# A change to a kernel

A Trainium2 kernel in raw Bass. Each change is traced through the code before it is run; then its result is given, and at the end why.

## The inputs

From the reference program:

~~~python
D_MODEL = 1024
BATCH = 1
SEQ = 512
DEPTH = 2
N_MIXERS = 2
N_CONV = (DEPTH + 1) // 2
N_ATTN = DEPTH // 2
CONV_WIDTH = 31
N_HEADS = 8
HEAD_DIM = D_MODEL // (2 * N_HEADS)
V_DIM = 2 * HEAD_DIM
Q_BLOCK = 128
NUM_BUCKETS = 32
MAX_EXACT = NUM_BUCKETS // 2
MAX_DISTANCE = 128
D_FF = int(math.ceil(8 * D_MODEL / 3 / 256) * 256)
PLE_DIM = 256
EPS = 1e-6
CHUNK = 64
A_HEADS = 8
A_HEAD_DIM = 64
A_WIDTH = A_HEADS * A_HEAD_DIM
IDX_HEADS = 8
IDX_DIM = 64
TOPK_MAX = 256
B_WIDTH = 512
B_GROUPS = 8
SHORT_CONV = 3
C_WIDTH = 512
POOL_WINDOWS = (2, 4, 8, 16)
C_GROUPS = len(POOL_WINDOWS)
C_GROUP_DIM = C_WIDTH // C_GROUPS
D_HEADS = 8
D_NOPE = 64
D_ROPE = 32
D_V = 64
Q_LORA = 384
KV_LORA = 256
ROPE_BASE = 10000.0
D_FF_2 = 2816
FFN_CONV = 3
LN_EPS = 1e-5
RMS_EPS = 1e-6
DN_ALPHA = (2 * DEPTH) ** 0.25
DN_BETA = (8 * DEPTH) ** -0.25
NEG = -1e30
EVEN_IN = sum(EVEN_SIZES)
EVEN_OUT = A_WIDTH + B_WIDTH
ODD_SIZES = (C_WIDTH, Q_LORA, KV_LORA, D_ROPE)
N_ODD = DEPTH // 2
def setup_inputs(seed=0):
    out = dict(first_inputs(seed))
    for name, value in second_inputs(seed + 1).items():
        if name != "x":
            out[name + "_2"] = value
    return out
def setup_inputs(seed=0):
    import zlib
    import numpy as np
    out = dict(_drawn_inputs(seed))
    spreads = {}
    factors = {'attn_lambda_k2': 2.992,
     'ple_norm_g': 3.713,
     'ada_b_2': 3.18,
     'ln_mix_g_2': 3.728,
     'ln_mix_b_2': 3.979,
     'ln_ffn_g_2': 3.982,
     'ln_ffn_b_2': 4.013,
     'q_norm_g_2': 8.0,
     'w_uq_2': 4.317,
     'kv_norm_g_2': 8.0}
    for name, (base, spread) in spreads.items():
        noise = np.random.default_rng([zlib.crc32(name.encode()), seed]).standard_normal(out[name].shape)
        drawn = base * np.exp(spread * noise) if base else spread * noise
        out[name] = __import__('jax').numpy.asarray(drawn.astype(out[name].dtype))
    for name, factor in factors.items():
        out[name] = (out[name] * factor).astype(out[name].dtype)
    return out
~~~

## The kernel

This version passes the check below. Parts that the changes do not touch are left out, as marked.

~~~python
import math
from contextlib import ExitStack
import concourse.bass as bass
import numpy as np
from concourse import mybir
F32 = mybir.dt.float32
F32R = mybir.dt.float32r
ALU = mybir.AluOpType
ACT = mybir.ActivationFunctionType
AX = mybir.AxisListType
P = 128
S = 512
D = 1024
DC = D // P
NB = S // P
FF = 2816
FC = FF // P
HC = FC // 2
# ... lines 19 to 35 left out
BANKS = 4
# ... lines 37 to 60 left out
def plan_slots():
    stages, loads, tiles_after, split_no, width = {}, [], [], [], []
    tiles = splits = 0
    def stage(name, slots, tiles_of_slot, transfers=1):
        nonlocal tiles, splits
        stages[name] = (len(loads), slots, tiles)
        for j in range(slots):
# ... lines 68 to 72 left out
            down = name.startswith("down")
            width.append(HC * P if down else DC * 160 if (name, j) == ("o_in", 4) else WIDTHS.get(name, SLOT))
    def ffn(n):
        for part in "ab":
# ... lines 77 to 106 left out
class Step:
    def __init__(self, first, counter=None, unroll=0):
        self.first, self.counter, self.unroll = first, counter, unroll
    def at(self, f):
        if self.counter is None:
            return f(self.first)
        return f(self.first) + self.counter * (f(self.first + self.unroll) - f(self.first))
def run_steps(engine, n, body, unroll=4, peel=0, tail=0):
    for j in range(min(peel, n)):
        body(Step(j))
    turns = (n - peel - tail) // unroll
    if turns > 1:
        with engine.Fori(0, turns) as i:
            for s in range(unroll):
                body(Step(peel + s, i, unroll))
    else:
        turns = 0
    for j in range(peel + turns * unroll, n):
        body(Step(j))
# ... lines 126 to 128 left out
    def next(self, sem, n=1):
        self.seen[sem.name] = self.seen.get(sem.name, 0) + n
        return self.seen[sem.name]
    def take(self, sem, n):
        return self.next(sem, n) - n
class Chain:
    def __init__(self, engine, sem):
        self.engine, self.sem = engine, sem
        self.base = self.local = 0
        self.per, self.step_base = 0, 0
    def begin(self, per):
        self.base += self.local
        self.local, self.per = 0, per
# ... lines 142 to 153 left out
def build(nc, a, out):
    stages, landed_due, tiles_after, split_no, slot_width = plan_slots()
    n_slots = len(slot_width)
    with ExitStack() as ctx:
# ... lines 158 to 164 left out
        def sem(name):
            return ctx.enter_context(nc.semaphore(name))
# ... lines 167 to 170 left out
        u_hi, u_lo = sb("u_hi", DC * S, F32R), sb("u_lo", DC * S, F32R)
# ... lines 172 to 177 left out
        p_sb, p_lo, p_hi = region(4 * S, ("p_sb", 0, 4 * S, F32), ("p_lo", 0, 2 * S, F32R), ("p_hi", 2 * S, 2 * S, F32R))
        mod = sb("mod", 96)
        small = sb("small", 64)
        ps = ctx.enter_context(nc.psum_tensor("ps", [P, 8, S], F32))
        bias_rows = nc.dram_tensor("bias_rows", [HEADS, 640], F32).ap()
        def chunk(t, c, n=1):
            return t[:, c * S:(c + n) * S]
        def pcol(name, i=0):
            at = PARAM_AT[name] + i
            return par[:, at:at + 1]
# ... lines 188 to 201 left out
        eps_rms, eps_ln = con[:, CONST_AT["eps"]:CONST_AT["eps"] + 1], con[:, CONST_AT["eps"] + 1:CONST_AT["eps"] + 2]
        sq = [chunk(tmp, 0), chunk(tmp, 1)]
        sum1, sum2 = chunk(tmp, 2), chunk(tmp, 3)
        rinv = [chunk(tmp, 4), chunk(tmp, 5)]
        act_tmp = [chunk(tmp, 6), chunk(tmp, 7)]
# ... lines 207 to 270 left out
        p_landed = sem("p_landed")
# ... lines 272 to 275 left out
        tile_done = sem("tile_done")
        tile_used = sem("tile_used")
        h_ready = sem("h_ready")
        squared = sem("squared")
        summed = sem("summed")
        stat_done = sem("stat_done")
# ... lines 282 to 288 left out
        rinv_done = sem("rinv_done")
        t_ready = sem("t_ready")
        hi_done = sem("hi_done")
        x_ready = sem("x_ready")
        w_rounded = sem("w_rounded")
        w_ready = sem("w_ready")
        p_rounded, p_ready = sem("p_rounded"), sem("p_ready")
# ... lines 296 to 302 left out
        pe_taps_used = sem("pe_taps_used")
        xn_ready = sem("xn_ready")
        act_done = sem("act_done")
        ada_used = sem("ada_used")
        ada_summed = sem("ada_summed")
# ... lines 308 to 313 stand in the diff
        bias_in = sem("bias_in")
        bias_mm = sem("bias_mm")
        bias_sb = sem("bias_sb")
        lam_in = sem("lam_in")
# ... lines 318 to 323 left out
        scaled = sem("scaled")
# ... lines 325 to 346 left out
        def _(sp):
# ... lines 348 to 354 left out
            def load(name, sources, unroll=4):
                k0, slots, _ = stages[name]
                def body(st):
                    s = (k0 + st.first) % RING
                    if k0 + st.first >= RING:
                        sp.wait_ge(tile_done, st.at(lambda j: tiles_after[k0 + j - RING]))
                    for dst, src in sources(st, raw[s]):
                        sp.dma_start(dst, src).then_inc(landed[s], 16)
# ... lines 363 to 379 left out
            def ffn(i, gate, up, dn, at_b=0):
                for z, part in enumerate("ab"):
                    first = z * HC * P
                    load(f"up{i}{part}", pair(gate, up, first, at_b + first))
                    load(f"down{i}{part}", plain(dn[first:first + HC * P], 0, HC, P))
            load("pw1", pair(a["conv_w_pw1"], a["conv_w_pw1"], 0, D))
# ... lines 386 to 393 stand in the diff
            load("wo", plain(a["attn_w_o"]))
            sp.wait_ge(bias_stored, 16)
            sp.wait_ge(mod_ready, n.next(mod_ready))
            for hd in range(HEADS):
                if hd >= 2:
                    sp.wait_ge(scores_ready, 2 * NB * (hd - 1))
                sp.dma_start(bias_tab[hd % 2], bass.AP(bias_rows.tensor, hd * 640, [[1, P], [1, S]])).then_inc(bias_landed[hd % 2], 16)
            sp.wait_ge(tile_done, stages["wo"][2] + 1)
            sp.dma_start(p_sb[:, 0:2 * S].rearrange("p (c n) -> p c n", c=2), a["p_t"][1].rearrange("(c p) n -> p c n", p=P)).then_inc(p_landed, 16)
# ... lines 403 to 412 left out
            sp.wait_ge(mod_ready, n.next(mod_ready))
            sp.dma_start(slopes, a["late"][:, 0:HEADS * P]).then_inc(tables_landed, 16)
# ... lines 415 to 419 left out
            sp.wait_ge(tile_done, stages["e_out"][2] + 1)
            sp.dma_start(rope_tab, a["late"][:, HEADS * P:]).then_inc(tables_landed, 16)
# ... lines 422 to 432 left out
            for c in range(DC):
                sp.wait_ge(h_out, c + 1)
                sp.dma_start(out[c * P:(c + 1) * P], chunk(h, c)).then_inc(out_stored, 16)
            sp.wait_ge(out_stored, 16 * DC)
        @block.tensor
        def _(pe):
            n = Tally()
            pe.sem_inc(tile_used, BANKS)
# ... lines 441 to 450 left out
            def open_tile(t0, st, per, i):
                t = lambda j: t0 + per * j + i
                pe.wait_ge(tile_used, st.at(lambda j: t(j) + 1))
# ... lines 454 to 460 left out
            def xu(k):
                return chunk(u_hi, k), chunk(u_lo, k)
            def plain_cols(w, i, k):
                return halves(w, lambda t: t[:, k * 256 + i * P:k * 256 + (i + 1) * P])
# ... lines 465 to 471 stand in the diff
                    w = slot_of(name, st)
                    for i in range(2):
                        bank = open_tile(t0, st, 2, i)
                        for k in range(kc[i]):
                            mm = product(bank, cols(w, i, k), x[i](k), k == 0, k == kc[i] - 1)
                        mm.then_inc(tile_done, 1)
                    if behind:
                        behind(st.first)
                if not wait:
# ... lines 481 to 486 stand in the diff
                        banks = [open_tile(t0, Step(0), 2, i) for i in range(2)]
                    for i in range(2):
                        if k < kc[i]:
                            mm = product(banks[i], cols(w, i, k), x[i](k), k == order[0], k == (order[-1] if kc[i] == DC else kc[i] - 1))
                            if k == order[-1]:
                                mm.then_inc(tile_done, 1 if kc[1] == DC else 2)
# ... lines 493 to 505 left out
            def stage_down(name):
                t0 = stages[name][2]
                x0 = n.take(x_ready, HC)
                def body(st):
                    w = slot_of(name, st)
                    bank = open_tile(t0, st, 1, 0)
                    for k in range(HC):
                        if k in (0, HC - 1):
                            pe.wait_ge(x_ready, x0 + (HC - 1 if k == 0 else HC))
                        mm = product(bank, halves(w, lambda t: t[:, k * P:(k + 1) * P]),
                                     (chunk(act_hi, k), chunk(act_lo, k)), k == 0, k == HC - 1)
                    mm.then_inc(tile_done, 1)
                run_steps(pe, DC, body, 4)
            def rms_stat(adds=9):
                n.take(squared, DC)
                pe.wait_ge(summed, n.next(summed, adds))
                pe.matmul(ps[:, 4], ones, sum2, start=True, stop=True).then_inc(stat_done, 1)
# ... lines 523 to 534 left out
            def values(name):
                t0 = stages[name][2]
                def body(st):
                    w = slot_of(name, st)
                    for i in range(2):
                        bank = open_tile(t0, st, 2, i)
                        for b in range(2):
                            for k in range(DC):
                                mm = product(bank[:, b * 256:(b + 1) * 256],
                                             halves(xu(k), lambda t: t[:, tok(2 * i + b)]),
                                             halves(w, lambda t: t[:, k * 256:(k + 1) * 256]), k == 0, k == DC - 1)
                        mm.then_inc(tile_done, 1)
                run_steps(pe, stages[name][1], body, 4)
            def attention(kind):
                spec = ATT[kind]
                G, C = spec["heads"], spec["comps"]
# ... lines 551 to 607 left out
                def stat(g):
                    pe.wait_ge(squared, n.next(squared))
                    if g > 0:
                        pe.wait_ge(ln_done, n.next(ln_done))
                    pe.matmul(ps[:, 3], ones, sq[g % 2], start=True, stop=True).then_inc(stat_done, 1)
# ... lines 613 to 640 left out
                for t in range(PE_TAPS[c]):
                    mm = pe.matmul(ps[:, 4 + c % 2], tap_diag(c, t), conv_in[c % 3][:, t:t + S], start=t == 0, stop=t == PE_TAPS[c] - 1)
                mm.then_inc(pe_taps_done, 1)
            stage_gemm("pw1", behind=lambda c: pe_taps(c - 1) if c else None)
            pe_taps(DC - 1)
# ... lines 646 to 659 stand in the diff
                rms_stat()
                mod_vector(1)
                def head_sums(j):
                    for t in (2 * j, 2 * j + 1):
                        pe.wait_ge(squared, n.next(squared))
                        if t >= 2:
                            pe.wait_ge(ln_done, n.next(ln_done))
                        pe.matmul(ps[:, 4 + t % 2], ones64, sq[t % 2], start=True, stop=True).then_inc(stat_done, 1)
# ... lines 668 to 680 left out
            mm.then_inc(tile_done, 1)
# ... lines 682 to 684 left out
            mm.then_inc(tile_done, 1)
# ... lines 686 to 783 left out
        def _(dve):
# ... lines 785 to 787 left out
            def read_tile(st, f):
                dve.wait_ge(tile_done, st.at(lambda j: f(j) + 1))
                return ps[:, f(st.first) % BANKS]
# ... lines 791 to 797 left out
            def sums_add(st, base, src, ln):
                s0, q0 = base
                if ln:
                    dve.wait_ge(summed, st.at(lambda j: s0 + 2 + 2 * j))
                    dve.tensor_tensor(sum1, sum1, src, ALU.add).then_inc(summed, 1)
                dve.wait_ge(squared, st.at(lambda j: q0 + j + 1))
                if not ln:
                    dve.wait_ge(summed, st.at(lambda j: s0 + 1 + j))
                dve.tensor_tensor(sum2, sum2, sq[st.first % 2], ALU.add).then_inc(summed, 1)
# ... lines 807 to 811 left out
            def rms_apply(gain, gain_at):
                i0, x0 = n.take(hi_done, DC), n.take(x_ready, DC)
                n.take(t_ready, DC)
                dve.wait_ge(rinv_done, n.next(rinv_done))
                for c in range(DC + 1):
                    if c < DC:
                        if c >= 2 or x0:
                            dve.wait_ge(x_ready, x0 + max(c - 1, 0))
                        dve.scalar_tensor_tensor(sq[c % 2], chunk(h, c), pcol(gain, gain_at + c), rinv[0],
                                                 ALU.mult, ALU.mult).then_inc(t_ready, 1)
                    if c >= 1:
                        low_u(c - 1, i0 + c)
            def ln_apply(src, gain, gain_at, last=False):
                mean, var = sum1, sum2
                i0 = n.take(hi_done, 0 if last else DC)
# ... lines 827 to 832 left out
                dve.wait_ge(rinv_done, n.next(rinv_done))
                for c in range(DC + 1):
                    if c < DC:
                        t = act_tmp[c % 2]
                        if c >= 2:
                            if last:
                                dve.wait_ge(h_out, c - 1)
                            else:
                                dve.wait_ge(hi_done, i0 + c - 1)
                        link(dve.tensor_tensor(t, chunk(src, c), mean, ALU.subtract))
                        dve.scalar_tensor_tensor(t, t, pcol(gain, gain_at + c), rinv[0],
# ... lines 844 to 854 stand in the diff
                    hc = chunk_at(h, st, lambda j: j)
                    if ln:
                        g = mod[:, gate + st.first:gate + st.first + 1] if st.counter is None else \
                            mod[:, bass.ds(st.at(lambda j: gate + j), 1)]
                        if first:
                            t = act_tmp[st.first % 2]
                            link(dve.tensor_scalar(t, bank, g, None, ALU.mult))
                            dve.scalar_tensor_tensor(hc, hc, DN_ALPHA, t, ALU.mult, ALU.add).then_inc(tile_used, 1)
                        else:
                            dve.scalar_tensor_tensor(hc, bank, g, hc, ALU.mult, ALU.add).then_inc(tile_used, 1)
                        if sums:
                            dve.wait_ge(tile_used, st.at(lambda j: BANKS + t0 + j + 1))
# ... lines 867 to 877 stand in the diff
                s = first % 4
                if st.counter is None:
                    acc = arena[:, first // 4 * D:(first // 4 + 1) * D]
                else:
                    acc = arena[:, bass.ds(st.at(lambda j: (jj(j) - s) // 4 * D), D)]
                for kk in range(2):
                    dve.wait_ge(ada_landed[kk], st.at(lambda j: 16 * (layer * 24 + jj(j) + 1)))
                    by = cond[:, 2 * s + kk:2 * s + kk + 1]
                    if s == 0 and kk == 0:
                        link(dve.tensor_scalar(acc, ada_slot[kk], by, None, ALU.mult))
                    else:
                        link(dve.scalar_tensor_tensor(acc, ada_slot[kk], by, acc, ALU.mult, ALU.add))
                    dve.sem_inc(ada_used, 1)
            def up_stage(i, part):
                t0 = stages[f"up{i}{part}"][2]
# ... lines 893 to 900 stand in the diff
                    dve.wait_ge(x_ready, st.at(lambda j: x0 + j))
                    dve.tensor_tensor(t, act_tmp[st.first % 2], bank, ALU.mult).then_inc(t_ready, 1)
# ... lines 903 to 909 stand in the diff
                if part == "b":
                    link.begin(0)
                    for j in (HC, HC + 1):
                        ada_step(i, Step(j), jj)
                    dve.sem_inc(ada_summed, 1)
            def up_conv_stage(i, layer, part):
                t0 = stages[f"up{i}{part}"][2]
                a0, i0, x0 = n.take(act_done, 3 * HC), n.take(hi_done, HC), n.take(x_ready, HC)
                n.take(t_ready, HC)
                z = 0 if part == "a" else HC
                def body(st):
                    link.step(st)
                    par_ = st.first % 2
                    tiles = [(act_tmp[par_], z), (rinv[par_], FC + z)]
                    banks = [read_tile(st, lambda j: t0 + 2 * j), read_tile(st, lambda j: t0 + 2 * j + 1)]
                    dve.wait_ge(act_done, st.at(lambda j: a0 + 3 * j + 2))
                    for back in (1, 2):
                        for (y, at), bank in zip(tiles, banks):
                            spare = 0 if back == 2 and y is tiles[1][0] else 1
                            tap = pcol_at("ffn_conv_w", st, lambda j: layer * 132 + (at + j) * 3 + 2 - back)
                            link(dve.scalar_tensor_tensor(y[:, back:], bank[:, 0:S - back], tap, y[:, back:], ALU.mult, ALU.add), spare)
                    dve.sem_inc(h_ready, 1)
                    dve.sem_inc(tile_used, 2)
                    dve.wait_ge(act_done, st.at(lambda j: a0 + 3 * j + 3))
                    dve.wait_ge(x_ready, st.at(lambda j: x0 + j))
                    dve.tensor_tensor(sq[par_], act_tmp[par_], rinv[par_], ALU.mult).then_inc(t_ready, 1)
                    low(sq[par_], chunk_at(act_hi, st, lambda j: j), chunk_at(act_lo, st, lambda j: j), st.at(lambda j: i0 + j + 1))
                link.begin(4)
                run_steps(dve, HC, body, 4)
                link.end(HC)
# ... lines 940 to 950 stand in the diff
                    link(dve.tensor_tensor(t, t, bank, ALU.mult))
                    hc = chunk_at(h, st, lambda j: j)
                    dve.tensor_tensor(hc, hc, t, ALU.add).then_inc(tile_used, 2)
                    if sums:
                        sums_add(st, base, hc, False)
                run_steps(dve, DC, body, 4)
                link.end(DC)
            def mod_stage(layer):
                link.begin(0)
                dve.wait_ge(mod_done, n.next(mod_done))
                m = mod[:, layer * 48:(layer + 1) * 48]
                at = PARAM_AT["ada_b"] + layer * 48
                link(dve.tensor_tensor(m, ps[:, 6, 0:48], par[:, at:at + 48], ALU.add))
                link(dve.tensor_scalar(m[:, 8:24], m[:, 8:24], 1.0, None, ALU.add))
                link(dve.tensor_scalar(m[:, 32:48], m[:, 32:48], 1.0, None, ALU.add))
                dve.sem_inc(mod_ready, 1)
            def attention(kind):
# ... lines 968 to 970 left out
                o0, s0 = n.take(o_done, G), n.take(scaled, 4 * G)
                n.take(squared, G if norm else 0)
                i0, x0 = [n.take(s_, G if norm else G // 2) for s_ in (hi_done, x_ready)]
                n.take(t_ready, G if norm else 0)
                out0 = 4 if kind == "mla" else 0
                def reciprocals(g):
                    dve.wait_ge(exp_done, e0 + (g + 1) * 4 * C)
                    if g > 0:
                        dve.wait_ge(scaled, s0 + 4 * g)
# ... lines 980 to 985 left out
                def mix(g):
                    for b in range(NB):
                        dve.wait_ge(scaled, s0 + 4 * g + b + 1)
                        dve.scalar_tensor_tensor(probs(kind, g, 0, b), probs(kind, g, 1, b), rowinv[:, 4 + b:5 + b],
                                                 probs(kind, g, 0, b), ALU.mult, ALU.add).then_inc(mixed, 1)
# ... lines 991 to 1045 left out
            base = sums_begin(False)
# ... lines 1047 to 1057 left out
            a0 = n.take(act_done, DC)
            base = sums_begin(True)
# ... lines 1060 to 1099 left out
            for c in range(DC):
                if c + 1 < DC:
                    conv_gate(c + 1)
                if c:
                    sums_add(Step(c - 1), base, chunk(conv_out, c - 1), True)
                conv_taps(c)
# ... lines 1106 to 1122 stand in the diff
                rms_apply("attn_norm_g", 0)
                mod_stage(0)
                n.take(squared, 2 * DC)
                t0 = stages["qk"][2]
                for j in range(9):
                    if j < 8:
                        for t in (2 * j, 2 * j + 1):
                            dve.tensor_copy(chunk(act, t), one_tile(t0 + t)).then_inc(tile_used, 1)
                    if j >= 1:
                        for t in (2 * j - 2, 2 * j - 1):
                            dve.wait_ge(rinv_done, n.next(rinv_done))
                            dve.scalar_tensor_tensor(chunk(act, t), chunk(act, t), pcol("q_norm_g" if t < 8 else "k_norm_g"),
                                                     rinv[t % 2], ALU.mult, ALU.mult).then_inc(qk_normed, 1)
                t0 = stages["v"][2]
                vv = v_sb[:].rearrange("p (b n) -> p b n", b=NB)
                for t in range(8):
# ... lines 1139 to 1145 stand in the diff
                low_u(c, i0 + c + 1)
            mod_stage(1)
            t0 = stages["e_index"][2]
            for t in range(5):
                link(dve.tensor_copy(chunk(act, E_QI + t), one_tile(t0 + t)))
                dve.sem_inc(tile_used, 1)
            link(dve.tensor_copy(index_raw, one_tile(t0 + 5)))
            dve.sem_inc(tile_used, 1)
# ... lines 1154 to 1205 left out
            a0 = n.take(act_done, 4)
# ... lines 1207 to 1224 left out
            i0, _ = n.take(hi_done, 4), n.take(x_ready, 4)
# ... lines 1226 to 1297 left out
            i0, x0 = n.take(hi_done, 4), n.take(x_ready, 4)
# ... lines 1299 to 1322 left out
        def _(pool):
            inverses = [0]
            def low_halves(name, first, last):
                k0 = stages[name][0]
                def body(st):
                    j = first + st.first
                    at = lambda x: k0 + first + x
                    r, width = (k0 + j) % RING, slot_width[k0 + j]
                    pool.wait_ge(w_rounded, st.at(lambda x: split_no[at(x)]))
                    pool.tensor_tensor(w_lo[r][:, 0:width], raw[r][:, 0:width], w_hi[(k0 + j) % HI_RING][:, 0:width].bitcast(F32),
                                       ALU.subtract).then_inc(w_ready, 1)
# ... lines 1334 to 1373 left out
        def _(sc):
            n = Tally()
            link = Chain(sc, a_chain)
            def tile_ready(st, f):
                sc.wait_ge(tile_done, st.at(lambda j: f(j) + 1))
                return ps[:, f(st.first) % BANKS]
            def squares(wait, src, ln, loop=True):
                s0 = n.take(summed, 18 if ln else 9)
                def body(st):
                    wait(st)
                    if loop or st.first >= 2:
                        sc.wait_ge(summed, st.at(lambda j: s0 + (2 * j if ln else j)))
                    sc.activation(sq[st.first % 2], chunk_at(src, st, lambda j: j), ACT.Square).then_inc(squared, 1)
                if loop:
                    run_steps(sc, DC, body, 4)
                else:
                    for c in range(DC):
                        body(Step(c))
            def split(k):
# ... lines 1393 to 1396 left out
                if slot >= HI_RING:
                    sc.wait_ge(tile_done, st.at(lambda j: tiles_after[f(j) - HI_RING]))
                sc.wait_ge(landed[slot % RING], st.at(lambda j: landed_due[f(j)]))
                width = slot_width[slot]
                sc.activation(w_hi[slot % HI_RING][:, 0:width], raw[slot % RING][:, 0:width], ACT.Copy).then_inc(w_rounded, 1)
            def split_after(name, st):
                k0 = stages[name][0]
# ... lines 1404 to 1417 stand in the diff
            def inverse_root(src, scale, eps, to, done=rinv_done, mark=None):
                link(sc.activation(to, src, ACT.Ln, bias=eps, scale=scale))
                if mark is not None:
                    sc.sem_inc(mark, 1)
                sc.activation(to, to, ACT.Exp, scale=-0.5).then_inc(done, 1)
            def rms():
                link.begin(0)
                sc.wait_ge(stat_done, n.next(stat_done))
                inverse_root(ps[:, 4], 1.0 / D, eps_rms, rinv[0])
                n.take(x_ready, DC)
                for c in range(DC):
                    sc.wait_ge(t_ready, n.next(t_ready))
                    high(chunk(u_hi, c), sq[c % 2])
            def ln(eps, finish, last=False):
                link.begin(0)
                sc.wait_ge(stat_done, n.next(stat_done, 2))
                sc.activation(sum1, ps[:, 4], ACT.Copy, scale=1.0 / D).then_inc(mean_done, 1)
# ... lines 1435 to 1439 left out
            def operand(c, src, func, bias, scale=1.0):
                if c >= 2:
                    sc.wait_ge(x_ready, n.seen.get(x_ready.name, 0) - 1)
                n.next(x_ready)
                sc.activation(sq[c % 2], src, func, bias=bias, scale=scale)
                sc.activation(chunk(u_hi, c), src, func, bias=bias, scale=scale).then_inc(hi_done, 1)
            def to_mixer(c, sh, scl):
                operand(c, chunk(h, c), ACT.Identity, mod[:, sh + c:sh + c + 1], mod[:, scl + c:scl + c + 1])
            def dn_finish(shift_name, at, sh, scl):
                def f(c, xn):
                    hc = chunk(h, c)
                    if sh is None:
                        sc.activation(hc, xn, ACT.Identity, bias=pcol(shift_name, at + c)).then_inc(h_out, 1)
# ... lines 1453 to 1456 left out
            def gates(name, func, which, biased=False):
                t0 = stages[name][2]
                def body(st):
                    bank = tile_ready(st, lambda j: t0 + 2 * j + which)
                    sc.wait_ge(tile_used, st.at(lambda j: BANKS + t0 + 2 * j - 2))
# ... lines 1462 to 1467 stand in the diff
                for kk in range(2):
                    if first >= 1:
                        sc.wait_ge(ada_used, st.at(lambda j: 2 * (layer * 24 + jj(j) - 1) + kk + 1))
                    at = st.at(lambda j: (jj(j) - s_) // 4 * D)
                    cols = slice(at, at + D) if st.counter is None else bass.ds(at, D)
                    rows = a["ada_w"][layer][(2 * s_ + kk) * P:(2 * s_ + kk + 1) * P]
                    sc.dma_start(ada_slot[kk], rows[:, cols]).then_inc(ada_landed[kk], 16)
            def swiglu(i, part):
# ... lines 1476 to 1482 stand in the diff
                    split_after(name, st)
                    sc.wait_ge(t_ready, st.at(lambda j: y0 + j + 1))
                    high(chunk_at(act_hi, st, lambda j: j), sq[st.first % 2])
                    ada_load(i, st, jj)
                run_steps(sc, HC, body, 4, tail=2)
                if part == "b":
                    ada_load(i, Step(HC), jj)
            def conv_taps(i, layer, part):
# ... lines 1491 to 1496 left out
                sc.wait_ge(tile_used, BANKS + t0)
                def body(st):
                    for k, (y, at) in enumerate([(act_tmp[st.first % 2], z), (rinv[st.first % 2], FC + z)]):
                        bank = tile_ready(st, lambda j: t0 + 2 * j + k)
                        tap = pcol_at("ffn_conv_w", st, lambda j: layer * 132 + (at + j) * 3 + 2)
                        sc.activation(y, bank, ACT.Copy, scale=tap).then_inc(act_done, 1)
                    split_after(name, st)
                    sc.wait_ge(h_ready, st.at(lambda j: h0 + j + 1))
                    y = rinv[st.first % 2]
                    sc.activation(y, y, ACT.Silu).then_inc(act_done, 1)
                    sc.wait_ge(t_ready, st.at(lambda j: y0 + j + 1))
                    high(chunk_at(act_hi, st, lambda j: j), sq[st.first % 2])
                run_steps(sc, HC, body, 4, tail=2)
            def attention(kind):
# ... lines 1511 to 1517 left out
                for g in range(G + 4 if norm else G + 3):
                    if g < G:
# ... lines 1520 to 1524 left out
                        for i in range(4 * C):
                            comp, b = i // 4, i % 4
                            sc.wait_ge(max_done, n.next(max_done))
                            sc.activation(probs(kind, g, comp, b), ps[:, 4 + items[0] % 4, 0:(b + 1) * P], ACT.Exp,
                                          bias=nmax[:, i:i + 1], accum_out=rowsum[:, i:i + 1]).then_inc(exp_done, 1)
# ... lines 1530 to 1563 left out
            s0 = n.take(summed, 18)
            def conv_square(c):
                sc.wait_ge(h_ready, n.next(h_ready))
                sc.wait_ge(summed, s0 + 2 * c)
                sc.activation(sq[c % 2], chunk(conv_out, c), ACT.Square).then_inc(squared, 1)
            for c in range(DC):
# ... lines 1570 to 1574 left out
                for i in range(SIDE_TAPS[c]):
# ... lines 1576 to 1578 left out
                    if i == 0:
                        if c >= 2:
                            sc.wait_ge(side_used, c - 1)
                        sc.activation(side_acc[c % 2], x, ACT.Identity, bias=pcol("conv_dw_b", c), scale=tap).then_inc(side_ready, 1)
                        continue
                    if m >= 3:
                        sc.wait_ge(side_added, m - 2)
                    sc.activation(side_prod[m % 3], x, ACT.Copy, scale=tap).then_inc(side_ready, 1)
# ... lines 1587 to 1604 stand in the diff
                        gate(Step(j))
                        split_after("ple1", Step(j))
                    break
                s0 = n.take(summed, 9)
                for c in range(DC + 1):
# ... lines 1610 to 1612 left out
                    if c >= 1:
                        sc.wait_ge(tile_used, BANKS + t0 + 2 * c)
                        sc.wait_ge(summed, s0 + c - 1)
                        sc.activation(sq[(c - 1) % 2], chunk(h, c - 1), ACT.Square).then_inc(squared, 1)
# ... lines 1617 to 1620 left out
                for j in range(9):
                    if j < 8:
                        for t in (2 * j, 2 * j + 1):
                            sc.wait_ge(tile_used, BANKS + t0 + t + 1)
                            if t >= 2:
                                sc.wait_ge(stat_done, st0 + t - 1)
                            sc.activation(sq[t % 2], chunk(act, t), ACT.Square).then_inc(squared, 1)
                        split_after("qk", Step(j))
                    if j >= 1:
                        for t in (2 * j - 2, 2 * j - 1):
                            sc.wait_ge(stat_done, st0 + t + 1)
                            if t >= 2:
                                sc.wait_ge(qk_normed, t - 1)
# ... lines 1634 to 1640 stand in the diff
            for c in range(DC):
                to_mixer(c, 0, 8)
            splits("e_index")
            splits("e_keyw")
            for i in range(3 * HEADS):
# ... lines 1646 to 1649 left out
                sc.activation(act_tmp[i % 2][:, 0:nk], ps[:, 4 + i % 4, 0:nk], ACT.Relu).then_inc(relu_done, 1)
# ... lines 1651 to 1654 left out
            for j in range(4):
                bank = tile_ready(Step(0), lambda _: t0 + 2 * j)
                sc.wait_ge(tile_used, BANKS + t0 + 2 * j - 2)
                sc.activation(act_tmp[j % 2], bank, ACT.Copy).then_inc(act_done, 1)
                split_after("e_conv", Step(j))
            splits("e_gate")
            sc.wait_ge(tile_done, stages["e_out"][2])
# ... lines 1662 to 1785 left out
~~~

## The check

Each version is built for the chip and then run in the instruction-level simulator with its race detector on. The run must end, and the outputs must be finite and agree with the reference within bounds. A version can fail by a data race, a semaphore race, a deadlock, NaN or inf, wrong values, a read of memory that it has not written, or a refusal by the build. The simulator fills memory that was never written with NaN and refuses most reads of bytes that still belong to an earlier tile. The race detector takes semaphore waits and drains, with what follows from them, as order. Queue order serves between TensorE's matmuls and transposes, except in the row-tile case below; on another engine it does not order a compute instruction's write after an earlier compute instruction's read, whatever the distance. It also counts as data races, when nothing orders them, two engines on one PSUM bank and 32-partition quadrant, reads included; two matmuls from different row tiles of one tiling mode into one bank and quadrant; and two Pool instructions in which different Q7 cores both read or both write the same 16 partitions, the cores being counted from each operand's start partition. A wait on an engine's compute instruction covers its earlier compute instructions. Most reads of SBUF or PSUM bytes last written under another tensor's name are refused, padding included.

## Change 1, to the kernel above

~~~diff
--- before.py
+++ after.py
@@ -308,6 +308,7 @@
         mod_done = sem("mod_done")
         mod_ready = sem("mod_ready")
         cond_ready = sem("cond_ready")
+        gate_scaled = sem("gate_scaled")
         d_chain, a_chain = sem("d_chain"), sem("a_chain")
         qk_normed = sem("qk_normed")
         ln_done = sem("ln_done")
@@ -386,8 +387,8 @@
             sp.wait_ge(bias_sb, 1)
             sp.dma_start(bias_rows, act[0:HEADS, 20 * S:20 * S + 640]).then_inc(bias_stored, 16)
             load("pw2", plain(a["conv_w_pw2"]))
+            sp.dma_start(p_sb[:, 0:2 * S].rearrange("p (c n) -> p c n", c=2), a["p_t"][0].rearrange("(c p) n -> p c n", p=P)).then_inc(p_landed, 16)
             ffn(0, a["ffn_w_gate"][0], a["ffn_w_up"][0], a["ffn_w_down"][0])
-            sp.dma_start(p_sb[:, 0:2 * S].rearrange("p (c n) -> p c n", c=2), a["p_t"][0].rearrange("(c p) n -> p c n", p=P)).then_inc(p_landed, 16)
             load("ple0", pair(a["ple_w_gate"][0], a["ple_w_proj"][0], kb=2))
             load("qk", plain(a["attn_w_qkv"]))
             load("v", plain(a["attn_w_qkv"], 2 * D))
@@ -465,7 +466,7 @@
             def pair_cols(w, i, k):
                 return halves(w, lambda t: t[:, i * DC * P + k * P:i * DC * P + (k + 1) * P])
             PLAIN = ("pw2", "qk", "wo", "e_index", "e_qk", "e_gate", "e_out", "o_in", "o_out")
-            def stage_gemm(name, x=(xu, xu), kc=(DC, DC), wait=True, behind=None, order=range(DC)):
+            def stage_gemm(name, x=(xu, xu), kc=(DC, DC), wait=True, behind=None, order=range(DC), stat=None):
                 t0 = stages[name][2]
                 cols = plain_cols if name in PLAIN else pair_cols
                 def body(st):
@@ -481,6 +482,8 @@
                     run_steps(pe, stages[name][1], body, 4)
                     return
                 for k in order:
+                    if stat and k == order[-2]:
+                        stat()
                     pe.wait_ge(x_ready, n.next(x_ready))
                     if k == order[0]:
                         w = slot_of(name, Step(0))
@@ -646,14 +649,12 @@
             ln_stat()
             stage_gemm("pw2")
             for i in range(2):
-                rms_stat()
                 for part in "ab":
-                    stage_gemm(f"up{i}{part}", wait=part == "a")
+                    stage_gemm(f"up{i}{part}", wait=part == "a", stat=rms_stat if part == "a" else None)
                     stage_down(f"down{i}{part}")
-                rms_stat()
                 mod_vector(0)
                 pe.wait_ge(p_ready, i + 1)
-                stage_gemm(f"ple{i}", (xu, lambda k: (chunk(p_hi, k), chunk(p_lo, k))), kc=(DC, 2))
+                stage_gemm(f"ple{i}", (xu, lambda k: (chunk(p_hi, k), chunk(p_lo, k))), kc=(DC, 2), stat=rms_stat)
                 if i:
                     mod_vector(1)
                     break
@@ -844,11 +845,11 @@
                                                  ALU.mult, ALU.mult).then_inc(xn_ready, 1)
                     if c >= 1 and not last:
                         low_u(c - 1, i0 + c)
-            def residual(name, bias=None, gate=None, first=True, sums=True):
+            def residual(name, bias=None, gate=None, first=True, sums=True, scaled=False, gain=None):
                 t0 = stages[name][2]
                 ln = gate is not None
                 base = sums_begin(ln) if sums else None
-                link.begin(1 if ln and first else 0)
+                link.begin(1 if (ln and first) or scaled else 0)
                 def body(st):
                     link.step(st)
                     bank = read_tile(st, lambda j: t0 + j)
@@ -867,11 +868,25 @@
                     elif bias is not None:
                         dve.scalar_tensor_tensor(hc, bank, pcol_at(bias, st, lambda j: j), hc,
                                                  ALU.add, ALU.add).then_inc(tile_used, 1)
+                    elif scaled:
+                        t = act_tmp[st.first % 2]
+                        link(dve.tensor_tensor(t, bank, rinv[0], ALU.mult))
+                        dve.tensor_tensor(hc, t, hc, ALU.add).then_inc(tile_used, 1)
                     else:
                         dve.tensor_tensor(hc, bank, hc, ALU.add).then_inc(tile_used, 1)
-                    if sums:
+                    if sums and not (gain and st.first == DC - 1):
                         sums_add(st, base, hc, ln)
-                run_steps(dve, DC, body, 4)
+                if gain:
+                    for c in range(DC):
+                        body(Step(c))
+                    i0, _ = n.take(hi_done, DC), n.take(x_ready, DC)
+                    for c in range(DC):
+                        dve.wait_ge(hi_done, i0 + c + 1)
+                        dve.scalar_tensor_tensor(chunk(u_lo, c), chunk(h, c), pcol(gain[0], gain[1] + c), chunk(u_hi, c).bitcast(F32),
+                                                 ALU.mult, ALU.subtract).then_inc(x_ready, 1)
+                    sums_add(Step(DC - 1), base, chunk(h, DC - 1), ln)
+                else:
+                    run_steps(dve, DC, body, 4)
                 link.end(DC)
             def ada_step(layer, st, jj):
                 first = jj(st.first)
@@ -893,8 +908,13 @@
                 a0, y0, i0, x0 = [n.take(s_, HC) for s_ in (act_done, t_ready, hi_done, x_ready)]
                 jj = (lambda j: j) if part == "a" else (lambda j: j + HC)
                 dve.wait_ge(cond_ready, 1)
+                if part == "a":
+                    dve.wait_ge(rinv_done, n.next(rinv_done))
                 def body(st):
                     link.step(st)
+                    bank = read_tile(st, lambda j: t0 + 2 * j)
+                    dve.tensor_tensor(act_tmp[st.first % 2], bank, rinv[0], ALU.mult).then_inc(gate_scaled, 1)
+                    ada_step(i, st, jj)
                     bank = read_tile(st, lambda j: t0 + 2 * j + 1)
                     dve.wait_ge(act_done, st.at(lambda j: a0 + j + 1))
                     t = sq[st.first % 2]
@@ -903,7 +923,6 @@
                     dve.wait_ge(t_ready, st.at(lambda j: y0 + j + 1))
                     dve.sem_inc(tile_used, 2)
                     low(t, chunk_at(act_hi, st, lambda j: j), chunk_at(act_lo, st, lambda j: j), st.at(lambda j: i0 + j + 1))
-                    ada_step(i, st, jj)
                 link.begin(2)
                 run_steps(dve, HC, body, 4)
                 link.end(HC)
@@ -940,11 +959,14 @@
             def ple_stage(i, sums):
                 t0 = stages[f"ple{i}"][2]
                 a0 = n.take(act_done, DC)
+                dve.wait_ge(rinv_done, n.next(rinv_done))
                 if sums:
                     base = sums_begin(False)
                 link.begin(1)
                 def body(st):
                     link.step(st)
+                    bank = read_tile(st, lambda j: t0 + 2 * j)
+                    dve.tensor_tensor(act_tmp[st.first % 2], bank, rinv[0], ALU.mult).then_inc(gate_scaled, 1)
                     bank = read_tile(st, lambda j: t0 + 2 * j + 1)
                     dve.wait_ge(act_done, st.at(lambda j: a0 + j + 1))
                     t = act_tmp[st.first % 2]
@@ -1106,17 +1128,16 @@
             sums_add(Step(DC - 1), base, chunk(conv_out, DC - 1), True)
             link.begin(0)
             ln_apply(conv_out, "conv_ln_g", 0)
-            residual("pw2", bias="conv_b_pw2")
+            residual("pw2", bias="conv_b_pw2", gain=("ffn_norm_g", 0))
             for i in range(2):
-                rms_apply("ffn_norm_g", i * DC)
                 if i == 0:
                     dve.wait_ge(bias_stored, 16)
                 for part in "ab":
                     up_stage(i, part)
-                    residual(f"down{i}{part}", sums=part == "b")
-                dve.wait_ge(p_rounded, i + 1)
-                dve.tensor_tensor(p_lo[:], p_sb[:, 0:2 * S], p_hi[:].bitcast(F32), ALU.subtract).then_inc(p_ready, 1)
-                rms_apply("ple_norm_g", i * DC)
+                    if part == "a":
+                        dve.wait_ge(p_rounded, i + 1)
+                        dve.tensor_tensor(p_lo[:], p_sb[:, 0:2 * S], p_hi[:].bitcast(F32), ALU.subtract).then_inc(p_ready, 1)
+                    residual(f"down{i}{part}", sums=part == "b", scaled=True, gain=("ple_norm_g", i * DC) if part == "b" else None)
                 ple_stage(i, sums=i == 0)
                 if i == 1:
                     break
@@ -1139,7 +1160,7 @@
                     dve.tensor_copy(vv[:, 2 * (t % 2):2 * (t % 2) + 2, t // 2 * 256:(t // 2 + 1) * 256],
                                     one_tile(t0 + t).rearrange("p (b n) -> p b n", b=2)).then_inc(tile_used, 1)
                 attention("diff")
-                residual("wo")
+                residual("wo", gain=("ffn_norm_g", DC))
             link.begin(0)
             i0, _ = n.take(hi_done, DC), n.take(x_ready, DC)
             for c in range(DC):
@@ -1404,14 +1425,35 @@
                 split((st, lambda j: k0 + j + HI_RING))
             def high(dst, src):
                 sc.activation(dst, src, ACT.Copy).then_inc(hi_done, 1)
-            def residual(name, ln, per=2):
+            def residual(name, ln, per=2, gain=None):
                 t0 = stages[name][2]
                 def wait(st):
                     if st.first >= per and st.first % per == 0:
                         split_after(name, Step(st.first // per - 1))
                     sc.wait_ge(tile_used, BANKS + t0 + st.first + 1)
-                squares(wait, h, ln, loop=False)
+                if gain is None:
+                    squares(wait, h, ln, loop=False)
+                else:
+                    s0 = n.take(summed, 9)
+                    n.take(x_ready, DC)
+                    for c in range(DC):
+                        if c == DC - 1:
+                            sc.wait_ge(tile_done, t0 + DC)
+                            for k in range(DC):
+                                if k == DC - 1:
+                                    sc.wait_ge(tile_used, BANKS + t0 + DC)
+                                sc.activation(chunk(u_hi, k), chunk(h, k), ACT.Copy, scale=pcol(gain[0], gain[1] + k)).then_inc(hi_done, 1)
+                        else:
+                            wait(Step(c))
+                        sc.wait_ge(summed, s0 + c)
+                        sc.activation(sq[c % 2], chunk(h, c), ACT.Square).then_inc(squared, 1)
+                    if per == 1:
+                        split_after(name, Step(DC - 2))
                 split_after(name, Step(DC // per - 1))
+                if gain is not None:
+                    link.begin(0)
+                    sc.wait_ge(stat_done, n.next(stat_done))
+                    inverse_root(ps[:, 4], 1.0 / D, eps_rms, rinv[0])
             def splits(name):
                 for j in range(stages[name][1]):
                     split_after(name, Step(j))
@@ -1462,6 +1504,13 @@
                     bias = pcol_at("conv_b_pw1", st, lambda j: DC + j) if biased else con[:, CONST_AT["zero"]:CONST_AT["zero"] + 1]
                     sc.activation(act_tmp[st.first % 2], bank, func, bias=bias).then_inc(act_done, 1)
                 return body
+            def scaled_gates(func, count):
+                a0 = n.take(gate_scaled, count)
+                def body(st):
+                    sc.wait_ge(gate_scaled, st.at(lambda j: a0 + j + 1))
+                    t = act_tmp[st.first % 2]
+                    sc.activation(t, t, func).then_inc(act_done, 1)
+                return body
             def ada_load(layer, st, jj):
                 first = jj(st.first)
                 s_ = first % 4
@@ -1476,7 +1525,7 @@
                 name = f"up{i}{part}"
                 y0 = n.take(t_ready, HC)
                 n.take(x_ready, HC)
-                gate = gates(name, ACT.Silu, 0)
+                gate = scaled_gates(ACT.Silu, HC)
                 jj = (lambda j: j + 1) if part == "a" else (lambda j: j + HC + 1)
                 def body(st):
                     gate(st)
@@ -1587,18 +1636,16 @@
             conv_square(DC - 2)
             conv_square(DC - 1)
             ln(eps_rms, lambda c, xn: operand(c, xn, ACT.Silu, pcol("conv_ln_b", c)))
-            residual("pw2", False)
+            residual("pw2", False, gain=("ffn_norm_g", 0))
             for i in range(2):
-                rms()
                 ada_load(i, Step(0), lambda j: j)
                 swiglu(i, "a")
+                sc.wait_ge(p_landed, 16 * (i + 1))
+                sc.activation(p_hi[:], p_sb[:, 0:2 * S], ACT.Copy).then_inc(p_rounded, 1)
                 splits(f"down{i}a")
                 swiglu(i, "b")
-                residual(f"down{i}b", False, 1)
-                sc.wait_ge(p_landed, 16 * (i + 1))
-                sc.activation(p_hi[:], p_sb[:, 0:2 * S], ACT.Copy).then_inc(p_rounded, 1)
-                rms()
-                gate = gates(f"ple{i}", ACT.Sigmoid, 0)
+                residual(f"down{i}b", False, 1, gain=("ple_norm_g", i * DC))
+                gate = scaled_gates(ACT.Sigmoid, DC)
                 t0 = stages[f"ple{i}"][2]
                 if i == 1:
                     for j in range(DC):
@@ -1634,7 +1681,7 @@
                             inverse_root(ps[:, 4 + t % 2], 1.0 / 64, eps_rms, rinv[t % 2], mark=ln_done)
                 splits("v")
                 attention("diff")
-                residual("wo", False)
+                residual("wo", False, gain=("ffn_norm_g", DC))
             link.begin(0)
             sc.wait_ge(mod_ready, 1)
             sc.wait_ge(tile_used, BANKS + stages["e_index"][2])
~~~

### Trace

1. Hunks in order.
 - New semaphore `gate_scaled`.
 - The `p_t[0]` transfer into `p_sb` moves ahead of the `ffn(0)` loads.
 - `stage_gemm` gains `stat`, run before k = `order[-2]`; it covers up{i}a and ple{i}, so the standalone `rms_stat()` calls go, bank 4.
 - DVE `residual` gains `scaled` (bank times `rinv[0]` through `act_tmp`) and `gain` (writes `u_lo`, increments `x_ready`, last sum deferred).
 - `up_stage` waits on `rinv_done` for part a, scales the gate bank into `act_tmp`, and runs `ada_step` earlier.
 - `ple_stage` does the same scaling.
 - The DVE driver drops `rms_apply` for ffn and ple and moves the `p_lo` write; `wo` gets a gain.
 - ScalarE `residual` writes `u_hi`, squares, and runs `inverse_root`.
 - `scaled_gates` works in place on `act_tmp`.
 - The ScalarE driver moves the `p_hi` write and drops `rms()`.

2. Algebra. `u` now holds h·gain without the per-token factor r. The gate gets r before Silu, the up bank stays raw, and down multiplies by r: r·W_down(silu(r·g)·u_raw). Since r is constant over features, this equals the old value. In ple only the gate uses `xu`; the projection uses p and needs no r. Both down{i}a and down{i}b pass `scaled=True`. Values agree up to rounding.

3. ScalarE `residual` with gain, down0b (per = 1). c = 1..6 call `split_after` for Steps 0..5. At c = 7 it waits `tile_done` t0+8 before Step 6 is split. Does PE tile 7 need a weight that this wait holds back? `split_after` covers slot j+`HI_RING`; the value is on a left-out line, but `tail=2` in `swiglu` fits 2. Step 5 then splits slot 7, so tile 7 can run. Bank reuse for tile 7 needs the release of tile 3, long given. For per = 2, slot 3 is split at c = 4. No block with that ring.

4. Overwriting `u_hi` and `u_lo`. PE readers of `u` in pw2, up b or wo finish before tile t0+8, and ScalarE waits for it. Chunks 0..6 of `h` are covered by `wait(Step(6))`, chunk 7 by `tile_used` BANKS+t0+8. DVE writes `u_lo` c after `hi_done` i0+c+1, so that order is inherited. Hi and lo both come from h·gain, with the F32 bitcast subtracted.

5. Counts. `summed`: begin 1, then eight adds, 9 in all. ScalarE square 7 waits s0+7, which is add 5, the last reader of `sq[1]`. DVE add 6 needs square 6, issued before the c = 7 work; add 7 follows the eight low writes and needs square 7, which has no PE dependence beyond `tile_done`. `rms_stat` waits 9. Both sides drop eight `t_ready`, and both take eight `x_ready`; DVE takes eight `hi_done`.

6. Could the PE stat wait close a cycle? Before k = 6 the PE waits for add 7. DVE issues all `x_ready` increments before that add without waiting on this gemm. ple slot 0 is split at Step 6, after square 7 and before ScalarE waits on `stat_done`. The chain runs k = 0..5, stat, `inverse_root`, `rinv_done`, DVE, so it is acyclic. Bank 4 is distinct from banks 0..3; the Trainium skill's PSUM page says a first matmul clears written bits only in its own bank, so the open groups keep their sums. For ple, bank i = 1 ends at k = 1, and the increment of 2 comes at k = 7.

7. Is `sum2` rewritten while stat reads it? In ple, the `rinv_done` wait stands before `sums_begin`. In up a it precedes everything, and pieces down a and up b do no sums. Where sums follow the scaled reads, as in down{i}b and ple0, `rinv[0]` is rewritten only after stat, which follows add 7 and hence the last scaled read. This closes.

8. `act_tmp` in `up_stage`. j = 0: DVE writes `act_tmp[0]`, `gate_scaled` a0+1; Silu in place, `act_done` a0+1; DVE product, then a `t_ready` wait. j = 2 rewrites after that wait. j = 10 ends on slot 0, also waited, so down a step 0 may write it. Totals are 11, 11 and 8 for up a, up b and ple on both sides.

9. `act_tmp` in down a, where `sums=False`. Step 0 reads slot 0 in the add; step 1's `link` waits on a later DVE instruction and covers it; step 2 may write. Last add, step 7, reads slot 1. Up b j = 0 writes slot 0 and its `ada_step` links wait, covering that add before j = 1 writes slot 1. For ple1 without sums, the link of step j+1 covers the add of step j. The spacing holds.

10. `ada_step` moved forward. At j it waits for load jj(j), which ScalarE issued at body j−1 after `high`; load j+1 waits for `ada_used` of j, already given earlier in DVE's step. At the boundary, part a's body 10 issues load 11, and part b starts with 11. Two links per step still match `link.begin(2)`. `tile_used` +2 follows the `t_ready` wait, which covers the gate-bank read too.

11. p data. For i = 1, the DMA into `p_sb` already came before ffn(1) in the passing order and survived that whole ffn, so no ffn code writes the region. ScalarE waits `p_landed` 32, writes `p_hi`, DVE waits `p_rounded` 2, writes `p_lo`. PE reads them after `p_ready`. ple0's reads ended before wo's first tile. For i = 0 the DMA now lands around pw2; whether a convolution buffer borrows `p_sb` is on left-out lines, and every printed use is for p. The DMA precedes the ffn loads, so the `p_landed` wait can be met.

12. Operand rules. Each scaled multiply has one PSUM and one SBUF tensor. ScalarE Copy with a `[P,1]` scale already serves `conv_taps`. `sq` as `t` in up a is written after `rinv_done`, hence after the sums' reads. Nothing illegal appears.

13. Weighing. No printed fault survives. The riskiest new access is the `u_hi`/`u_lo` overwrite at the end of a residual, closed by `sc.wait_ge(tile_done, t0 + DC)`. Residual doubt is the earlier `p_sb` transfer and the ring depth, both on unseen lines. The forecast is that the version passes.

Verdict before the run: it passes the check (chance of passing: 84 in 100).

### Result

The version deadlocked.

~~~text
DeadlockException: Deadlock detected!
simulate(): machine quiescent with 7 timeline(s) still parked — deadlock:
  Core 0: ACT waits for DVE, DVE waits for ACT.
  The program has branches, so an instruction said to be still to come may never run.
  Core 0: ACT is stuck at I-18257 (Activation, kernel.py:1512): gate_scaled (Sem154) is 23 and must be >= 24. DVE I-11720 (TensorTensor, kernel.py:969) adds 1 on each pass of its loop, and DVE is stuck in that loop at I-11744; 21 more instructions would add to it.
  Core 0: DVE is stuck at I-11744 (RegisterAlu, just before kernel.py:807): squared (Sem117) is 32 and must be >= 33. ACT I-18263 (Activation, kernel.py:1663) would add 1, but comes 4 instructions after I-18257, where ACT is stuck; 84 more instructions would add to it.
  Core 0: SP is stuck at I-240 (DMACopy, kernel.py:363): tile_done (Sem114) is 90 and must be >= 92. PE I-2723 (Matmult, kernel.py:459) would add 1, but comes 24 instructions after I-2699, where PE is stuck; 244 more instructions would add to it.
  Core 0: PE is stuck at I-2699 (EventSemaphore, just before kernel.py:457): w_ready (Sem135) is 53 and must be >= 54. PL I-16868 (TensorTensor, kernel.py:1353) adds 1 on each pass of its loop, and PL is stuck in that loop at I-16880; 113 more instructions would add to it.
  Core 0: PL is stuck at I-16880 (TensorTensor, kernel.py:1353): w_rounded (Sem134) is 53 and must be >= 54. ACT I-18260 (Activation, kernel.py:1422) would add 1, but comes 2 instructions after I-18257, where ACT is stuck; 146 more instructions would add to it.
~~~

## Trying a fix

ACT waits for `gate_scaled` 24. Both halves of up0 give 22 and `ple0` step 0 gives one, so 24 is step 1's scaling. DVE is stuck at `squared` 33: four eight-chunk sums give 32, so 33 is `ple0` chunk 0's square, awaited in `sums_add` at the end of step 0. The message puts that square four instructions after ACT's blocked gate. So ACT runs gate c before square c-1, while DVE needs that square before scaling gate c. The `gate_scaled` multiply added to `ple_stage` set this off; formerly the gate read PSUM without DVE. A repair must put square c-1 before gate c. Moving the square on ScalarE leaves DVE's looped body alone. `ple1` has no sums, and the residual squares wait for no gate.

~~~diff
--- before.py
+++ after.py
@@ -1655,11 +1655,11 @@
                 s0 = n.take(summed, 9)
                 for c in range(DC + 1):
-                    if c < DC:
-                        gate(Step(c))
-                        split_after("ple0", Step(c))
                     if c >= 1:
                         sc.wait_ge(tile_used, BANKS + t0 + 2 * c)
                         sc.wait_ge(summed, s0 + c - 1)
                         sc.activation(sq[(c - 1) % 2], chunk(h, c - 1), ACT.Square).then_inc(squared, 1)
+                    if c < DC:
+                        gate(Step(c))
+                        split_after("ple0", Step(c))
                 rms()
                 link.begin(0)
~~~

Square c-1 now needs only DVE's step c-1, whose gate ran in the previous pass; DVE can then finish its sum and scale gate c. Counts, the `summed` wait guarding `sq` and the split order stay the same. PE's next slot is likely split one pass ahead, so the later split should close no cycle. The remaining risk is a second fault after `ple0`, in the `wo` gain or layer 1, which this deadlock would have hidden. Chance of passing: 83 in 100.

The patched version passed the check.

The pass confirms that squaring chunk c-1 before gate c removes the cycle; the patched version was not run on a chip. The patch cures the fault and keeps the change. It adds no wait: with the change, DVE's scaling of gate c already follows the add of its step c-1. "formerly the gate read PSUM without DVE" is false: it waited for `BANKS + t0 + 2 * j - 2`, DVE's step two back. "A repair must put square c-1 before gate c" is too strict: DVE scaling gate c before its sum of chunk c-1 would break this cycle too. The fourth sum and the slot lead rest on left-out lines.

## Why change 1 failed

The deciding rule comes from the code and the message: each engine's stream stops at an unmet wait, so a result issued behind that wait cannot release it. Before the change, gate 1's `tile_done` and `tile_used` waits needed nothing behind chunk 0's sum, so the late square was harmless. The Trainium skill's page on debugging hangs lists unsatisfiable waits as a cause, so a chip would hang too (not run).

The trace in hindsight. Step 8 is where the fault was missed. It closed with "Totals are 11, 11 and 8 for up a, up b and ple on both sides". Matching totals were taken to mean that the orders fit; the `sums=True` body of `ple0` was never run against ScalarE's loop. Of the two ple stages, step 9 looked only at `ple1` without sums, and step 6 looked for a cycle through the stat wait, not through the squares.

The printed `if c >= 1:` with its square of `chunk(h, c - 1)` shows that the square lags one trip. DVE's `sums_add(st, base, hc, False)` in the same stage has no lag. The gate call stood on left-out lines 1610 to 1612, which the patch prints ahead of the square; with it there, two trips by hand show the block.

Step 13's "No printed fault survives" was therefore false. The doubts it named, the `p_sb` transfer and the ring depth, play no part: the patched version passed with both as they were. The counts in steps 5 and 10 hold on recount.

To carry over. When a change makes one engine wait for a new per-step product of another, run the first two trips of both loops side by side. Look for a consumer that already lags one trip, and whether the producer waits on that lagging result before it makes the next product.
